# A change to a kernel

A Trainium2 kernel in raw Bass. Each change is traced through the code before it is run; then its result is given, and at the end why.

## The inputs

From the reference program:

~~~python
D_MODEL = 1024
BATCH = 1
SEQ = 256
DEPTH = 2
HEAD_DIM = 64
ROPE_THETA = 10000.0
Q_BLOCK = 128
LN_EPS = 1e-5
NSA_HEADS = 8
NSA_KV_HEADS = 2
NSA_GROUP = NSA_HEADS // NSA_KV_HEADS
CMP_BLOCK = 32
CMP_STRIDE = 16
CMP_HIDDEN = 2 * HEAD_DIM
SLC_BLOCK = 64
SLC_TOPN = 16
WINDOW = 512
FORCE_BONUS = 1.0e4
MOBA_HEADS = 8
MOBA_BLOCK = 256
MOBA_TOPK = 3
MOBA_Q_BLOCK = 32
SB_HEADS = 16
N_GROUPS = 4
EXPERTS_PER_GROUP = 4
N_EXPERTS = N_GROUPS * EXPERTS_PER_GROUP
TOPK_IN_GROUP = 2
EXPERT_HIDDEN = 256
DEEPNORM_ALPHA = float((2 * DEPTH) ** 0.25)
DEEPNORM_BETA = float((8 * DEPTH) ** -0.25)
N_EVEN = (DEPTH + 1) // 2
N_ODD = DEPTH // 2
NSA_Q_W = NSA_HEADS * HEAD_DIM
NSA_KV_W = NSA_KV_HEADS * HEAD_DIM
NSA_GATE_W = 3 * NSA_HEADS
MOBA_W = MOBA_HEADS * HEAD_DIM
EVEN_WIDTHS = (NSA_Q_W, NSA_KV_W, NSA_KV_W, NSA_KV_W, NSA_KV_W, NSA_KV_W, NSA_KV_W,
               NSA_GATE_W, MOBA_W, MOBA_W, MOBA_W)
EVEN_IN_W = sum(EVEN_WIDTHS)
EVEN_OUT_W = NSA_Q_W + MOBA_W
def setup_inputs(seed=0):
    out = dict(first_inputs(seed))
    for name, value in second_inputs(seed + 1).items():
        if name != "x":
            out[name + "_2"] = value
    return out
def setup_inputs(seed=0):
    import zlib
    import numpy as np
    out = dict(_drawn_inputs(seed))
    spreads = {}
    factors = {'nsa_cmp_pos_k': 34.641,
     'nsa_cmp_pos_v': 4.882,
     'moe_b_grp': 5.964,
     'moe_b_rt': 3.05,
     'gla_fwd_gate_b_2': 3.784,
     'gla_norm_w_2': 9.542,
     'router_group_b_2': 19.604,
     'router_expert_b_2': 4.121,
     'final_norm_w_2': 8.102,
     'norm2_w_2': 3.534}
    for name, (base, spread) in spreads.items():
        noise = np.random.default_rng([zlib.crc32(name.encode()), seed]).standard_normal(out[name].shape)
        drawn = base * np.exp(spread * noise) if base else spread * noise
        out[name] = __import__('jax').numpy.asarray(drawn.astype(out[name].dtype))
    for name, factor in factors.items():
        out[name] = (out[name] * factor).astype(out[name].dtype)
    return out
~~~

## The kernel

This version passes the check below. Parts that the changes do not touch are left out, as marked.

~~~python
import itertools
import numpy as np
import concourse.bass as bass
from concourse import mybir
from concourse.alu_op_type import AluOpType as ALU
from contextlib import ExitStack
F32 = mybir.dt.float32
I32 = mybir.dt.int32
ACT = mybir.ActivationFunctionType
AX = mybir.AxisListType.X
P = 128
S = 256
T = S // P
D = 1024
KT = D // P
HD = 64
HALF = HD // 2
CH = 512
# ... lines 19 to 29 left out
C_KC, C_VC, C_KS, C_VS, C_KW, C_VW, C_GA, C_QM, C_KM, C_VM = (
# ... lines 31 to 35 left out
GCH = 64
ROT = 8
MOE = [(4, 256, 2, 20), (4, 256, 2, 20), (8, 512, 8, 36)]
G = 4
CAP = [32, 32, 32]
SPLIT = [True, True, False]
SLOTS = [c * T if split else c for c, split in zip(CAP, SPLIT)]
NMOE = len(MOE)
ROUTER_COLS = [32, 32, 64]
# ... lines 45 to 81 left out
    count = (d <= 64).astype(float) + (d % 4 == 0) + (d % 16 == 0)
# ... lines 83 to 95 left out
UNITS = [m[2] // 2 for m in MOE]
PAIRS = [m[0] // 2 for m in MOE]
GATHERS = [KT * m[0] * n // CH for m, n in zip(MOE, SLOTS)]
# ... lines 99 to 136 left out
    kind, h = job
    return h % 4 if kind in ("slc", "win") else h // 2 + (4 if kind == "moba" else 0)
def job_tile(job):
    kind, h = job
    return h % 4 if kind in ("slc", "win") else h // 2 + 4
def job_half(job):
    kind, h = job
# ... lines 144 to 153 left out
def build(nc, a, out):
    ctx = ExitStack()
    with ctx:
        def sb(name, cols, dt=F32):
            return ctx.enter_context(nc.sbuf_tensor(name, [P, cols], dt))
        def sem(name):
            return ctx.enter_context(nc.semaphore(name))
        WEIGHTS = sb("weights", NSLOT * SLOT)
        CONSTS = sb("consts", CONST_W)
        X_ = sb("residual", T * D)
        XT_ = sb("x_transposed", KT * S)
        MIX = sb("mixed", T * D)
        NORM_ = sb("norm_params", 2 * 2 * D)
        PJ = sb("projected", 6208)
        QK = sb("heads_transposed", 14 * S)
        WK = sb("work", 4352)
        SMALL = sb("small_params", 2000)
        MISC = sb("misc", 2200)
        GATE_W = sb("gla_gate_w", 2 * S)
        POS_I = sb("positions", T, I32)
# ... lines 174 to 179 stand in the diff
        def const(name):
            o, n = CONST_AT[name]
            return CONSTS[:, o:o + n]
        ident = const("ident")
        X = X_[:, :].rearrange("p (t d) -> p t d", t=T)
        XT = XT_[:, :].rearrange("p (k s) -> p k s", k=KT)
# ... lines 186 to 202 left out
        router_b = [small(m[3]) for m in MOE]
        router_sums = small(4 * MOE[0][3])
        router_biased = small(KT * MOE[0][3])
        logit_parts = router_biased[:, 0:P]
        router_held = [small(KT * n).rearrange("p (k n) -> p k n", k=KT) for n in ROUTER_COLS]
# ... lines 208 to 216 left out
        veps, lnv, rstd, newton = (misc(8) for _ in range(4))
# ... lines 218 to 248 left out
        dve_step = sem("dve_step")
# ... lines 250 to 271 left out
        parts_ready = sem("parts_ready")
        logits_psum = sem("logits_psum")
        rexp_in = sem("rexp_in")
        rexp = sem("rexp")
        onehot_ready = sem("onehot_ready")
        rank_psum = sem("rank_psum")
# ... lines 278 to 284 left out
        acc_begun = sem("acc_begun")
        first_p_ready = sem("first_p_ready")
# ... lines 287 to 317 left out
        p_ready = sem("p_ready")
        pwT_psum = sem("pwT_psum")
        pwT_act = sem("pwT_act")
        pwT_dve = sem("pwT_dve")
        xc_psum = sem("xc_psum")
        xc_act = sem("xc_act")
        xc_dve = sem("xc_dve")
# ... lines 325 to 329 left out
        y1_psum = sem("y1_psum")
        xp_ready = sem("xp_ready")
        gate_w_cleared = sem("gate_w_cleared")
        extra_loaded = [sem("extra0_loaded"), sem("extra1_loaded")]
# ... lines 334 to 339 stand in the diff
        quarters_loaded = [sem(f"quarters{i}_loaded") for i in range(3)]
        part_psum = sem("part_psum")
        part_ready = sem("part_ready")
        square_ready = sem("square_ready")
# ... lines 344 to 377 left out
        def job_operands(job):
# ... lines 379 to 387 left out
            k, v, gate = (4, C_VS, 1) if kind == "slc" else (5, C_VW, 2)
# ... lines 389 to 402 left out
        W0, W1, W2, W3 = (WK[:, 1024 * i:1024 * (i + 1)] for i in range(4))
# ... lines 404 to 413 left out
        XC_COLS = max(KT * m[0] * n for m, n in zip(MOE, SLOTS))
        xcT = PJ[:, 0:XC_COLS]
        XT_KEPT = xcT[:, 0:KT * P].rearrange("p (k s) -> p k s", k=KT)
        XP = PJ[:, XC_COLS:XC_COLS + T * D].rearrange("p (t k c) -> p t k c", t=T, k=KT)
        PB, PW = QK[:, 0:512], QK[:, 512:1024]
        PWT = QK[:, 1024:1536].rearrange("p (a s) -> p a s", a=2)
        SPENT = CONST_W - 5 * CH
        EXTRA_PARTS = [[PJ[:, 4096:6144], QK[:, 1536:3584]],
# ... lines 422 to 444 left out
        HT = WK[:, 1024:1536]
        HT_TILE = [HT[:, 256 * i:256 * (i + 1)].rearrange("p (f s) -> p f s", f=2) for i in range(T)]
# ... lines 447 to 453 left out
        masked_, first_, second_, equal_, chosen_, weight_, left_ = (work(T * 32) for _ in range(7))
# ... lines 455 to 672 left out
        def _(pe):
# ... lines 674 to 690 left out
            def transpose_x(k, src, waits, then, between):
                for t in range(T):
                    waits(t)
                    transpose_tile(src, t)
                    if t == 0:
                        then(0)
                between()
                then(1)
            def keep_clock_up(n, bank, moving=const("count")):
                for _ in range(n):
                    mm(BANK[bank][:, :], ident, moving, start=True, stop=True)
# ... lines 702 to 776 left out
            def seed_sum(t, half):
                return mm(BANK[4 + 2 * t + half][:, :], ident, X[:, t, half * CH:(half + 1) * CH], start=True, stop=False)
            def counts(L):
                GE = G * MOE[L][0]
                A = [chosen_[:, t * GE:(t + 1) * GE] for t in range(T)]
                count = [COUNT_BANK[L][:, i * GE:(i + 1) * GE] for i in range(2)]
                if SPLIT[L]:
                    mm(count[0], const("ones"), A[0], start=True, stop=True)
                    mm(count[1], const("ones"), A[1], start=True, stop=True).then_inc(count_psum, 1)
# ... lines 786 to 814 stand in the diff
                    mm(BANK[1][:, 0:4 * MOE[0][3]], const("ones"), router_sums, start=True, stop=True).then_inc(router_psum, 1)
                out_part(n, 1, 0, 4)
                out_part(n, 0, 1, 7, kts)
                pe.wait_ge(x_raw, T * L + 1)
                transpose_tile(by_k(X), 0)
                out_part(n, 1, 1, 5, range(0, 1))
                pe.wait_ge(router_ready, 1)
                logits_by_part(0)
# ... lines 823 to 864 stand in the diff
                        if t and kt == KT - 1:
                            i.then_inc(part_psum, 1)
            def attention(jobs, first, pairs0, extras):
                dil = jobs[0][0] == "dil"
                pr_, pts = (PR, PTS) if dil else (AB_PR, AB_PTS)
                def scores(j):
# ... lines 871 to 875 left out
                    for t in range(T):
                        for b in range(2):
                            q, k, _, _ = job_operands(jobs[j + b])
                            keys = S if dil or t else P
                            col = t * (S if dil else P)
# ... lines 881 to 892 left out
                def values(j):
                    two = (j - 1, j)
                    kind, h = jobs[j - 1]
                    pair = job_pair(jobs[j]) + pairs0
                    ob = BANK[4 + pair % 2]
                    opens = first_of_pair(jobs, j - 1)
                    if opens and pair >= 2:
                        pe.wait_ge(o_copied, pair - 1)
# ... lines 901 to 909 left out
                    for t in range(T):
                        q0 = 0 if dil or t == 0 else P
                        k0 = t * S
# ... lines 913 to 1049 left out
            def moe(L):
                E, F, _, _ = MOE[L]
# ... lines 1052 to 1060 left out
                def gather(g, after_two=None):
                    pe.wait_ge(p_ready, (g + G * L) * 2 + 1)
                    per_bank = KT // gathers
                    for n in range(gathers):
                        if n >= 2:
                            pe.wait_ge((xc_act, xc_dve)[n % 2], (g * gathers + gather0) // 2 + n // 2 if isinstance(g, int)
                                       else g * (gathers // 2) + (gather0 // 2 + n // 2))
                        for j in range(per_bank):
                            kt = n * per_bank + j
                            to = BANK[2 + n % 2][:, j * W:(j + 1) * W]
                            for t in range(T):
                                place = PB[:, t * WP:(t + 1) * WP]
                                if SPLIT[L]:
                                    i = mm(to.rearrange("p (q t s) -> p q t s", t=T, s=cap)[:, :, t, :], XP[:, t, kt, :],
                                           place.rearrange("p (q s) -> p q s", s=cap), start=True, stop=True)
                                else:
                                    i = mm(to, XP[:, t, kt, :], place, start=t == 0, stop=t == T - 1)
                        i.then_inc(xc_psum, 1)
                        if n == 1 and after_two:
                            after_two()
# ... lines 1081 to 1093 left out
                def group(g, last):
# ... lines 1095 to 1097 left out
                    begun = isinstance(g, int) and g == 0
                    def load(kind, u):
                        i = (first_chunk(units, kind, u) - NSLOT) // 2
                        if first and 0 <= i < 3:
                            pe.wait_ge(quarters_loaded[i], 16 * 6)
                        for c in range(2):
                            n = chunk_no(L, first_chunk(units, kind, u) + c, last)
                            pe.wait_ge(slot_loaded[n % NSLOT], g * (16 * per_group // NSLOT) + loaded_value(n))
                        return [slot(n - 1), slot(n)]
# ... lines 1107 to 1111 left out
                    def hidden(kind, u):
# ... lines 1113 to 1115 left out
                        for e in range(per_chunk):
                            for kt in range(KT):
                                if (kind, u, e) == ("gate", 0, 0):
                                    rows_copied(kt)
                                for c in range(2):
                                    q = (u * per_chunk + e) * 2 + c
                                    col = e * KT * F + kt * F
# ... lines 1123 to 1128 left out
                    def hidden_T(u):
                        b = BANK[0 if u == units - 1 else 2]
                        pe.wait_ge(h_ready, g * units + (unit0 + u + 1))
                        for f in range(4):
                            step = F // P
                            ap = HB[:, (f // step) * F + f % step:(f // step + 1) * F:step]
                            i = nc.tensor.transpose(b[:, f * P:(f + 1) * P], ap, ident)
                        i.then_inc(hT_psum, 1)
                    def down(u, a, half):
# ... lines 1138 to 1147 left out
                        if a == SPLIT[L] and u == units - 1 and not last:
                            for s_ in (xc_act, xc_dve) if quads else ((xc_act, xc_dve)[half],):
                                pe.wait_ge(s_, g * (gathers // 2) + (gather0 // 2 + gathers))
                        n = chunk_no(L, first_chunk(units, "down", u), last)
                        step = F // P
                        hT = hidden_rows(L, u)
                        if SPLIT[L]:
                            for f in range(step):
                                for e in range(2):
                                    for c in range(2):
# ... lines 1158 to 1164 stand in the diff
                                if extra and u == units - 1:
                                    pe.wait_ge(last_quarter[f], 16 * 2)
                                sliced = extra and u == SLICE_UNIT and f < 2
                                if extra and u == SLICE_UNIT and f == 2:
                                    load("down", u)
                                for hh in range(2):
                                    for c in range(2):
                                        r0 = rows * ((u + hh) % 2) + n_slots * c
                                        col = f * D + hh * CH
# ... lines 1174 to 1187 left out
                    def down_of_tile(a, half):
# ... lines 1189 to 1193 left out
                        for f in range(2):
                            for q in range(4):
                                e, c = q // 2, q % 2
                                col = (e * 2 + f) * D + half * CH
                                i = mm(LAST_DOWN_BANK[a, half][cap * q:cap * (q + 1), :], HT_TILE[a][:, f, cap * q:cap * (q + 1)],
                                       early_weights(c, col // CH), start=f == 0, stop=f == 1)
                        if half == 0:
# ... lines 1201 to 1234 stand in the diff
                        hidden_of_tile("gate", 1, 4, KT, gate)
                        pe.wait_ge(pwT_act, g + (G * L + 1))
                        down_of_tile(0, 0)
                        down_of_tile(0, 1)
                        add_residual(L, 0, 0)
# ... lines 1240 to 1242 left out
                        hidden_of_tile("up", 1, 0, KT, up)
# ... lines 1244 to 1250 left out
                    def scatter_last(u):
                        for s_ in (y0_ready, y1_ready):
                            pe.wait_ge(s_, g * pairs + (pair0 + pairs))
# ... lines 1254 to 1258 left out
                    def scatter(u, a, half):
                        pair = u * pairs_per_unit + a
                        pe.wait_ge((y0_ready, y1_ready)[half], g * pairs + (pair0 + pair + 1))
                        if quads and pair % 2 == 0:
                            return
                        if pair == (1 if quads else 0):
                            pe.wait_ge(pwT_act, g + (G * L + 1))
                        if pair == 2 and half == 0 and not quads:
                            pe.wait_ge(pwT_dve, g + 1)
                        final = last and pair == pairs - 1
                        block = pair // 2 if quads else pair
                        for t in (a,) if SPLIT[L] else range(T):
                            w = PWT[:, 0, t * P:(t + 1) * P] if SPLIT[L] else PWT[:, block, t * P:(t + 1) * P]
                            i = mm(BANK[4 + 2 * t + half][:, :], w, YS[:, block % 2, half, :], start=L < 2 and begun,
                                   stop=last and (SPLIT[L] or final))
                        if half == 0 and last and SPLIT[L] and pair == 0:
                            i.then_inc(acc_half, 1)
                        if half == 1 and final:
# ... lines 1277 to 1282 stand in the diff
                    for u in range(units):
                        if u == 1 and first or u == 0 and L == 2 and not first:
                            for s_ in (xc_act, xc_dve):
                                pe.wait_ge(s_, g * (gathers // 2) + (gather0 // 2 + gathers // 2))
# ... lines 1287 to 1291 left out
                        if u == 0:
                            pe.wait_ge(p_ready, g * 2 + (2 * G * L + 2))
                            blocks = WP // P
                            for block in range(blocks):
# ... lines 1296 to 1298 left out
                                if block % 2 or block == blocks - 1:
                                    i.then_inc(pwT_psum, 1)
# ... lines 1301 to 1314 left out
                    pe.wait_ge(pwT_act, g + (G * L + 1))
# ... lines 1316 to 1338 left out
                with pe.If(flag > 0):
# ... lines 1340 to 1345 left out
                    step = F // P
# ... lines 1347 to 1546 left out
        def _(act):
            ac = nc.scalar.activation
            steps = [0]
            def link(i):
                steps[0] += 1
                i.then_inc(act_step, 1)
                act.wait_ge(act_step, steps[0])
            act.dma_start(CONSTS[:, 0:FIRST_CONSTS], a["constants"][:, 0:FIRST_CONSTS]).then_inc(first_consts_loaded, 16)
            def transpose_x(k, before_last=None):
                for b in range(3):
                    if b == 2 and before_last:
                        before_last()
                    t, h = b // 2, b % 2
                    act.wait_ge(xt_psum, 4 * k + b + 1)
                    ac(XT[:, 4 * h:4 * h + 4, t * P:(t + 1) * P], BANK[b][:, :].rearrange("p (k s) -> p k s", k=4), ACT.Copy).then_inc(xt_act, 1)
# ... lines 1562 to 1577 left out
            def rstd_from(k, tiles=range(T)):
                for t in tiles:
                    act.wait_ge(var_ready, root_no(k, t))
                    link(ac(lnv[:, t:t + 1], veps[:, t:t + 1], ACT.Ln))
                    ac(rstd[:, t:t + 1], lnv[:, t:t + 1], ACT.Exp, scale=-0.5).then_inc(rstd_ready, 1)
# ... lines 1583 to 1603 left out
            def take_moba_half(c, t):
                col = W_COL0[c]
# ... lines 1606 to 1646 left out
            def moe(L, k):
                n = NORM_OF_XT[k]
                def normalised(t):
                    act.wait_ge(scale_ready, T * L + t + 1)
                    ac(XP[:, t, :, :], X[:, t, :].rearrange("p (c k) -> p k c", k=KT), ACT.Identity,
# ... lines 1652 to 1660 stand in the diff
                    for i, w in enumerate((group_exp, gap_exp)):
# ... lines 1662 to 1678 stand in the diff
                rows = 2 * SLOTS[L]
                pwT_banks = -(-T * MOE[L][0] * CAP[L] // CH)
                pwT0 = G * sum(-(-T * m[0] * c // CH) for m, c in zip(MOE[:L], CAP[:L]))
                pwT_cols = min(T * MOE[L][0] * CAP[L], CH)
                def gathered_others():
                    for n in range(0, gathers, 2):
                        act.wait_ge(xc_psum, gather0 + n + 1)
# ... lines 1686 to 1688 left out
                        i.then_inc(xc_act, 1)
                def last_outputs(g, pair, bank):
                    act.wait_ge(early_psum, L + 1)
                    ac(YS[:, pair % 2, 1, :], bank[:, :], ACT.Copy).then_inc(y1_ready, 1)
                def outputs(g, pair, banks=DOWN_BANK):
                    act.wait_ge(y_psum, g * pairs + (pair0 + pair + 1))
                    r0 = rows * (pair % 2) if rows < P else 0
                    src = banks[pair, 0] if SPLIT[L] else BANK[2]
                    ac(YS[r0:r0 + rows, (pair // 2 if rows < P else pair) % 2, 0, :], src[r0:r0 + rows, :], ACT.Copy).then_inc(y0_ready, 1)
                def last_group_by_tile(g):
                    act.wait_ge(tile0_psum, 3 * L + 1)
                    ac(SG[:, 0:CH // 2], BANK[0][:, 0:CH // 2], ACT.Silu).then_inc(tile0_silu, 1)
                    act.wait_ge(pwT_psum, g * pwT_banks + (pwT0 + 1))
                    ac(PWT[:, 0, :], BANK[2][:, 0:S], ACT.Copy).then_inc(pwT_act, 1)
                    act.wait_ge(chunk_done, g * per_group + (chunk_no(L, first_chunk(units, "gate", 0), True) + 2))
# ... lines 1704 to 1711 left out
                def group(g, last):
# ... lines 1713 to 1715 left out
                    act.wait_ge(pwT_psum, g * pwT_banks + (pwT0 + 1))
# ... lines 1717 to 1851 left out
        def _(dve):
# ... lines 1853 to 1855 left out
            def link(i):
                steps[0] += 1
                i.then_inc(dve_step, 1)
                dve.wait_ge(dve_step, steps[0])
            def transpose_x(k):
                dve.wait_ge(xt_psum, 4 * k + 4)
                cp(XT[:, 4:8, P:S], BANK[3][:, :].rearrange("p (k s) -> p k s", k=4)).then_inc(xt_dve, 1)
# ... lines 1863 to 1879 left out
            def normalise(k, kind, dst, t, from_psum=False, before_last=None):
# ... lines 1881 to 1892 left out
                else:
                    for cols in (slice(0, CH), slice(CH, D)) if from_psum else (slice(0, D),):
                        src = BANK[4 + 2 * t + cols.start // CH][:, :] if from_psum else X[:, t, cols]
                        to = XP[:, t, :, :].rearrange("p k c -> p c k") if dst is None else dst[:, t, cols]
# ... lines 1897 to 1908 left out
            def router_inputs(L):
                NR = MOE[L][3]
# ... lines 1911 to 1924 left out
            def fold_norm():
                dve.wait_ge(router_psum, 1)
                for L in range(2):
                    NR = MOE[L][3]
# ... lines 1929 to 1937 left out
            def add_second_half(L, t, n, alpha, k, kind):
                dve.wait_ge(*((out_psum, 2 * L + 2) if t == 0 else (chunk_done, n + 2)))
                c = X[:, t, CH:D]
                stt(c, c, alpha, BANK[4 + t][:, :], ALU.mult, ALU.add).then_inc(x_raw, 1)
# ... lines 1942 to 1944 left out
            def scale_of(L, t, k, kind):
                dve.wait_ge(rstd_ready, root_no(k, t))
                sharpen(rstd[:, t:t + 1], veps[:, t:t + 1], newton[:, t:t + 1])
                if kind == "layer":
                    stt(shift[:, t:t + 1], mean_var[:, t, 0:1], -1.0, rstd[:, t:t + 1], ALU.mult, ALU.mult).then_inc(scale_ready, 1)
# ... lines 1950 to 1952 left out
            def in_order_of_place(L, dst, src, t):
                units = UNITS[L]
                GE = G * MOE[L][0]
# ... lines 1956 to 1958 left out
            def choose(L, t):
                E, NR, cap = MOE[L][0], MOE[L][3], CAP[L]
                GE, WP = G * E, E * cap
                tile = lambda w, n: w[:, t * n:(t + 1) * n]
                by_group = lambda w: tile(w, GE).rearrange("p (g e) -> p g e", g=G)
                lg = tile(rlog, NR)
                tie = const("descend")
# ... lines 1966 to 1974 stand in the diff
                link(stt(masked, tile(group_other, G).unsqueeze(2).to_broadcast([P, G, E]), -BIG,
                         lg[:, G:NR].rearrange("p (g e) -> p g e", g=G), ALU.mult, ALU.add))
                link(nc.vector.reduce_max(max1[:, t:t + 1], tile(masked_, GE), AX))
                link(stt(equal, masked, max1[:, t:t + 1], tie_e, ALU.is_equal, ALU.mult, accum_out=tie_sum_t))
                link(ts(tile(first_, GE), tile(equal_, GE), 2.0, tie_sum_t, ALU.mult, ALU.is_gt))
                link(stt(tile(masked_, GE), tile(first_, GE), -BIG, tile(masked_, GE), ALU.mult, ALU.add))
                link(nc.vector.reduce_max(max2[:, t:t + 1], tile(masked_, GE), AX))
                link(stt(equal, masked, max2[:, t:t + 1], tie_e, ALU.is_equal, ALU.mult, accum_out=tie_sum_t))
                link(ts(tile(second_, GE), tile(equal_, GE), 2.0, tie_sum_t, ALU.mult, ALU.is_gt))
                tt(tile(chosen_, GE), tile(first_, GE), tile(second_, GE), ALU.add).then_inc(onehot_ready, 1)
                dve.wait_ge(onehot_ready, T * L + t + 1)
                far = equal_
# ... lines 1987 to 1993 stand in the diff
                    rank = rank.rearrange("p (g u c) -> p g u c", g=G, c=2)
                tt(d, rank, s_, ALU.add).then_inc(place_ready, 1)
                dve.wait_ge(place_ready, T * L + t + 1)
                tt(PB[:, t * WP:(t + 1) * WP].rearrange("p (n s) -> p n s", s=cap), const("iota")[:, 0:cap].unsqueeze(1).to_broadcast([P, E, cap]),
                   place_[:, t * E:(t + 1) * E].unsqueeze(2).to_broadcast([P, E, cap]), ALU.is_equal).then_inc(first_p_ready, 1)
# ... lines 1999 to 2062 left out
            for v, (b, col) in enumerate(((2, S), (3, 0))):
                dve.wait_ge(qt_psum, 3 + v)
                for h in range(2):
                    for half in range(2):
                        n = NC16 - half
                        rows = slice(HD * half, HD * half + HD)
# ... lines 2069 to 2087 left out
            def attention(jobs, first, pairs0, extras):
# ... lines 2089 to 2109 left out
                for s in range(len(jobs) + 5):
# ... lines 2111 to 2125 left out
                    if s >= 5 and last_of_pair(jobs, s - 5):
                        j = s - 5
                        pair = job_pair(jobs[j]) + pairs0
# ... lines 2129 to 2175 left out
            def moe(L, k, norms):
                E, F, _, NR = MOE[L]
                units, pairs, gathers = UNITS[L], PAIRS[L], GATHERS[L]
                n0, per_group = N_MOE[L], 6 * units
                unit0, pair0, gather0 = G * sum(UNITS[:L]), G * sum(PAIRS[:L]), G * sum(GATHERS[:L])
                cap, n_slots, split = CAP[L], SLOTS[L], SPLIT[L]
                WP = E * cap
                rows = 2 * n_slots
                W = E * n_slots
# ... lines 2185 to 2191 left out
                def one_hot(g):
                    view = lambda w: w[:, 0:T * WP].rearrange("p (n s) -> p n s", s=cap)
                    at = lambda w: w[:, 0:T * G * E].rearrange("p (g n) -> p g n", g=G)[:, bass.ds(g, 1), :].rearrange(
                        "p o n -> p (o n)").unsqueeze(2).to_broadcast([P, T * E, cap])
                    places = const("iota")[:, 0:cap].unsqueeze(1).to_broadcast([P, T * E, cap])
                    tt(view(PB), places, at(place_), ALU.is_equal).then_inc(p_ready, 1)
                    return lambda: (dve.wait_ge(p_ready, g * 2 + (2 * G * L + 1)),
# ... lines 2199 to 2210 stand in the diff
                def first_rows():
                    dve.wait_ge(part_psum, 1)
                    for h in range(2):
                        tt(xcT[:, 0:KT * W].rearrange("p (k s) -> p k s", k=KT)[:, 4 * h:4 * h + 4, 0:rows],
# ... lines 2215 to 2221 stand in the diff
                dve.wait_ge(rexp, 2 * L + 1)
                link(nc.vector.reduce_sum(group_sum, by_tile(group_exp, G), AX))
                dve.wait_ge(rexp, 2 * L + 2)
                link(ts(weight1, gap_exp, 1.0, None, ALU.add))
                link(tt(weight1, weight1, group_sum, ALU.mult))
                link(nc.vector.reciprocal(weight1, weight1))
                link(tt(weight2, weight1, gap_exp, ALU.mult))
                GE = G * E
                link(tt(by_tile(first_, GE), by_tile(first_, GE), weight1.unsqueeze(2).to_broadcast([P, T, GE]), ALU.mult))
                link(tt(by_tile(second_, GE), by_tile(second_, GE), weight2.unsqueeze(2).to_broadcast([P, T, GE]), ALU.mult))
                link(tt(weight_[:, 0:T * GE], first_[:, 0:T * GE], second_[:, 0:T * GE], ALU.add))
                for t in range(T):
# ... lines 2234 to 2240 stand in the diff
                    link(ts(over_f[:, 0:1], over_f[:, 0:1], float(cap), None, ALU.is_gt))
                    cp(OVER_I[:, 0:1], over_f[:, 0:1]).then_inc(over_ready, 1)
                if L == 2:
                    find_overflow()
                dve.wait_ge(first_p_ready, T * (L + 1))
                tt(view(PW), view(PB), weight_by_place_[:, 0:T * E].unsqueeze(2).to_broadcast([P, T * E, cap]), ALU.mult).then_inc(p_ready, 2)
                if L < 2:
                    dve.wait_ge(xp_ready, T * (L + 1))
                    dve.wait_ge(norm_loaded[0], NORM_VALUE[2 * L])
                    for t in range(T):
                        link(stt(X[:, t, :], X[:, t, :], mean_var[:, t, 0:1], NORM[:, 0, 0, :], ALU.subtract, ALU.mult))
                        stt(X[:, t, :], X[:, t, :], rstd[:, t:t + 1], NORM[:, 0, 1, :], ALU.mult, ALU.add).then_inc(normed, 1)
                    find_overflow()
                def gathered_others():
                    for n in range(1, gathers, 2):
                        dve.wait_ge(xc_psum, gather0 + n + 1)
# ... lines 2257 to 2259 left out
                        i.then_inc(xc_dve, 1)
                def outputs(g, pair, last=False, banks=DOWN_BANK):
                    if L == 2 and last and pair < 2:
                        dve.wait_ge(extra_psum, pair + 1)
                    elif pair % (pairs // units) == pairs // units - 1:
                        dve.wait_ge(chunk_done, g * per_group + (chunk_no(L, first_chunk(units, "down", pair * units // pairs), last) + 2))
# ... lines 2266 to 2270 left out
                    cp(YS[r0:r0 + rows, (pair // 2 if rows < P else pair) % 2, 1, :], src[from0:from0 + rows, :]).then_inc(y1_ready, 1)
                def transposed(g, u):
                    dve.wait_ge(hT_psum, g * units + (unit0 + u + 1))
                    by_f = lambda w: w.rearrange("p (f s) -> p f s", f=4)
                    cp(hidden_rows(L, u), by_f(BANK[0 if u == units - 1 else 2][:, :])[:, :, 0:rows]).then_inc(hT_ready, 1)
# ... lines 2276 to 2560 left out
~~~

## The check

Each version is built for the chip and then run in the instruction-level simulator with its race detector on. The run must end, and the outputs must be finite and agree with the reference within bounds. A version can fail by a data race, a semaphore race, a deadlock, NaN or inf, wrong values, a read of memory that it has not written, or a refusal by the build. The simulator fills memory that was never written with NaN and refuses most reads of bytes that still belong to an earlier tile.

## Change 1, to the kernel above

~~~diff
--- before.py
+++ after.py
@@ -174,6 +174,9 @@
         OVER_I = sb("overflow", 1, I32)
         BANKS = ctx.enter_context(nc.psum_tensor("bank", [P, 8 * CH], F32))
         BANK = [BANKS[:, i * CH:(i + 1) * CH] for i in range(8)]
+        ROWS0_BANKS = (4, 5, 6, 7)
+        RANKS = (BANK[4][:, S:CH], BANK[4][:, S:CH], BANK[1])
+        LOGITS = ((BANK[0], BANK[2]), (BANK[0], BANK[2]), (BANK[0], BANK[0]))
         COUNT_BANK = (BANK[5], BANK[5], BANK[3])
         DOWN_BANK = {(0, 0): BANK[1], (0, 1): BANK[0], (1, 0): BANK[2], (1, 1): BANK[3]}
         LAST_DOWN_BANK = {(0, 0): BANK[2], (0, 1): BANK[3], (1, 0): BANK[1], (1, 1): BANK[0]}
@@ -334,6 +337,8 @@
         extra_psum = sem("extra_psum")
         early_loaded = sem("early_loaded")
         early_psum = sem("early_psum")
+        rows0_psum = sem("rows0_psum")
+        rows0_ready = sem("rows0_ready")
         slices_loaded = sem("slices_loaded")
         quarter_free = sem("quarter_free")
         last_quarter = [sem(f"last_quarter{f}") for f in range(4)]
@@ -786,29 +791,29 @@
                 else:
                     mm(count[0], const("ones"), A[0], start=True, stop=False)
                     mm(count[0], const("ones"), A[1], start=False, stop=True).then_inc(count_psum, 1)
+            def ranks(L, t):
+                GE = G * MOE[L][0]
+                A = [chosen_[:, i * GE:(i + 1) * GE] for i in range(T)]
+                rank = [RANKS[L][:, i * GE:(i + 1) * GE] for i in range(2)]
+                pe.wait_ge(onehot_ready, T * L + t + 1)
+                if t and not SPLIT[L]:
+                    mm(rank[1], const("ones"), A[0], start=True, stop=False)
+                mm(rank[t], const("before"), A[t], start=t == 0 or SPLIT[L], stop=True).then_inc(rank_psum, 1)
             def out_and_route(L, k, n, kts):
                 GE, NR = G * MOE[L][0], MOE[L][3]
-                A = [chosen_[:, t * GE:(t + 1) * GE] for t in range(T)]
-                rank = [BANK[1][:, i * GE:(i + 1) * GE] for i in range(2)]
-                count = [COUNT_BANK[L][:, i * GE:(i + 1) * GE] for i in range(2)]
                 cols = ROUTER_COLS[L]
                 tiles = P // cols
                 def logits_by_part(t):
                     for kt in range(KT):
                         xt_copied(k, t, kt)
                         r = cols * (kt % tiles)
-                        i = mm(BANK[0][r:r + cols, t * P:(t + 1) * P], router_held[L][:, kt, :], XT[:, kt, t * P:(t + 1) * P],
+                        i = mm(LOGITS[L][t][r:r + cols, t * P:(t + 1) * P], router_held[L][:, kt, :], XT[:, kt, t * P:(t + 1) * P],
                                start=kt < tiles, stop=kt >= KT - tiles)
                     i.then_inc(parts_psum, 1)
                 def logits(t):
                     pe.wait_ge(parts_ready, T * L + t + 1)
-                    mm(BANK[0][:, S + t * 64:S + t * 64 + NR], logit_parts, const("quarters" if cols == 32 else "halves")[:, 0:NR],
+                    mm(LOGITS[L][t][:, S + t * 64:S + t * 64 + NR], logit_parts, const("quarters" if cols == 32 else "halves")[:, 0:NR],
                        start=True, stop=True).then_inc(logits_psum, 1)
-                def ranks(t):
-                    pe.wait_ge(onehot_ready, T * L + t + 1)
-                    if t and not SPLIT[L]:
-                        mm(rank[1], const("ones"), A[0], start=True, stop=False)
-                    mm(rank[t], const("before"), A[t], start=t == 0 or SPLIT[L], stop=True).then_inc(rank_psum, 1)
                 out_part(n, 0, 0, 6, kts)
                 if L == 0:
                     pe.wait_ge(router_sums_ready, 1)
@@ -823,42 +828,44 @@
                 out_part(n, 1, 1, 5, range(1, 2))
                 logits(0)
                 out_part(n, 1, 1, 5, range(2, 6))
-                ranks(0)
+                ranks(L, 0)
                 out_part(n, 1, 1, 5, range(6, KT))
                 if L == 2:
                     seed_sum(0, 0)
                 else:
-                    first_gather(L, 0, range(4, KT))
+                    rows_of_tile0(L, range(4, KT))
                 pe.wait_ge(x_raw, T * L + 2)
                 transpose_tile(by_k(X), 1)
                 logits_by_part(1)
-                if L == 2:
-                    seed_sum(0, 1)
+                if L < 2:
+                    rows_of_tile0(L, range(0, 4))
                     logits(1)
-                    seed_sum(1, 0)
-                    first_gather(L, 0)
-                else:
-                    first_gather(L, 0, range(0, 2))
-                    logits(1)
-                    first_gather(L, 0, range(2, 4))
-                    keep_clock_up(2, 4)
-                ranks(1)
-                if L == 2:
-                    seed_sum(1, 1).then_inc(acc_begun, 1)
+                    return
+                seed_sum(0, 1)
+                logits(1)
+                seed_sum(1, 0)
+                first_gather(L, 0)
+                keep_clock_up(1, 3, X[:, 0, 0:CH])
+                ranks(L, 1)
+                seed_sum(1, 1).then_inc(acc_begun, 1)
                 first_gather(L, 1)
-                if L == 2:
-                    counts(L)
+                counts(L)
             FIRST_BANKS = (2, 3, 6, 7)
-            def first_gather(L, t, kts=range(KT)):
-                E, W, cap = MOE[L][0], MOE[L][0] * SLOTS[L], CAP[L]
-                WP, rows = E * cap, 2 * SLOTS[L]
+            def rows_of_tile0(L, kts):
+                pe.wait_ge(xp_ready, T * L + 1)
+                pe.wait_ge(first_p_ready, T * L + 1)
+                for kt in kts:
+                    i = mm(BANK[ROWS0_BANKS[kt // 2]][:, kt % 2 * P:(kt % 2 + 1) * P], XP[:, 0, kt, :], PB[:, 0:P], start=True, stop=True)
+                    if kt % 2:
+                        i.then_inc(rows0_psum, 1)
+            def first_gather(L, t):
+                WP, rows = MOE[L][0] * CAP[L], 2 * SLOTS[L]
                 pe.wait_ge(xp_ready, T * L + t + 1)
                 pe.wait_ge(first_p_ready, T * L + t + 1)
-                for kt in kts:
+                for kt in range(KT):
                     if SPLIT[L]:
-                        to = BANK[FIRST_BANKS[kt // 2]][:, kt % 2 * W:(kt % 2 + 1) * W].rearrange("p (q t s) -> p q t s", t=T, s=cap)[:, :, t, :]
-                        i = mm(to, XP[:, t, kt, :], PB[:, t * WP:(t + 1) * WP].rearrange("p (q s) -> p q s", s=cap), start=True, stop=True)
-                        if t and kt % 2:
+                        i = mm(BANK[FIRST_BANKS[kt // 2]][:, kt % 2 * P:(kt % 2 + 1) * P], XP[:, t, kt, :], PB[:, t * WP:(t + 1) * WP], start=True, stop=True)
+                        if kt % 2:
                             i.then_inc(xc_psum, 1)
                     else:
                         i = mm(BANK[2][:, kt * rows:(kt + 1) * rows], XP[:, t, kt, :], PB[:, t * WP:t * WP + rows], start=t == 0 and kt == 0, stop=t == 1 and kt == KT - 1)
@@ -1158,7 +1165,8 @@
                                         q = 2 * e + c
                                         s0 = n_slots * c + cap * a
                                         col = (e * step + f) * D + half * CH
-                                        i = mm(DOWN_BANK[a, half][cap * q:cap * (q + 1), :], hT[:, e * step + f, s0:s0 + cap],
+                                        held = HT_TILE[a][:, f, cap * q:cap * (q + 1)] if begun else hT[:, e * step + f, s0:s0 + cap]
+                                        i = mm(DOWN_BANK[a, half][cap * q:cap * (q + 1), :], held,
                                                slot(n + c)[:, col:col + CH], start=f == 0, stop=f == step - 1)
                         else:
                             for f in range(step):
@@ -1201,34 +1209,60 @@
                             i.then_inc(y_psum, 1)
                         else:
                             i.then_inc(y1_psum if a == 0 else early_psum, 1)
-                    def hidden_of_tile(kind, a, k0, k1, w):
+                    def hidden_of_tile(kind, a, k0, k1, w, first_kt=0):
                         bank, o = BANK[0 if kind == "gate" else 1], a * F
+                        last_kt = (first_kt - 1) % KT
                         for kt in range(k0, k1):
-                            if kind == "gate" and a == 0:
+                            if kind == "gate" and a == begun:
                                 rows_copied(kt)
+                            elif kind == "gate" and begun and kt % 2 == 0:
+                                pe.wait_ge(rows0_ready, 4 * L + (kt - 4) % KT // 2 + 1)
                             for q in range(4):
                                 e, c = q // 2, q % 2
                                 col = e * KT * F + kt * F
                                 i = mm(bank[cap * q:cap * (q + 1), o:o + F], x[:, kt, q * n_slots + cap * a:q * n_slots + cap * (a + 1)],
-                                       w[c][:, col:col + F], start=kt == 0, stop=kt == KT - 1)
+                                       w[c][:, col:col + F], start=kt == first_kt, stop=kt == last_kt)
                                 if kt == KT - 1 and a and q >= 2:
                                     i.then_inc(chunk_done, 1)
-                        if k1 == KT and a == 0:
+                        if k1 == KT and a == 0 and last:
                             i.then_inc(tile0_psum, 1)
                     def hidden_T_of_tile(a):
                         pe.wait_ge(*((tile0_hidden, 2 * L + 1) if a == 0 else (h_ready, g + (unit0 + 1))))
                         for f in range(2):
                             i = nc.tensor.transpose(BANK[0 if a else 3][:, f * P:(f + 1) * P], HB[:, a * F + f:(a + 1) * F:2], ident)
                         i.then_inc(hT_psum if a else tile0_psum, 1)
+                    def transposed_weights():
+                        pe.wait_ge(p_ready, g * 2 + (2 * G * L + 2))
+                        for t in range(T):
+                            i = nc.tensor.transpose(BANK[2][:, t * P:(t + 1) * P], PW[:, t * WP:t * WP + P], ident)
+                        i.then_inc(pwT_psum, 1)
+                    def first_group_by_tile():
+                        gate = load("gate", 0)
+                        hidden_of_tile("gate", 0, 4, KT, gate, 4)
+                        hidden_of_tile("gate", 0, 0, 4, gate, 4)
+                        ranks(L, 1)
+                        up = load("up", 0)
+                        hidden_of_tile("up", 0, 0, 2, up)
+                        first_gather(L, 1)
+                        hidden_of_tile("up", 0, 2, KT, up)
+                        hidden_of_tile("gate", 1, 0, KT, gate)
+                        counts(L)
+                        transposed_weights()
+                        hidden_of_tile("up", 1, 0, KT, up)
+                        pe.wait_ge(pwT_act, g + (G * L + 1))
+                        gather(g + 1, lambda: hidden_T(0))
+                        for a in range(T):
+                            for half in range(2):
+                                down(0, a, half)
+                        for a in range(T):
+                            for half in range(2):
+                                scatter(0, a, half)
                     def last_group_by_tile():
                         gate = load("gate", 0)
                         hidden_of_tile("gate", 0, 0, KT, gate)
                         up = load("up", 0)
                         hidden_of_tile("up", 0, 0, KT, up)
-                        pe.wait_ge(p_ready, g * 2 + (2 * G * L + 2))
-                        for t in range(T):
-                            i = nc.tensor.transpose(BANK[2][:, t * P:(t + 1) * P], PW[:, t * WP:t * WP + P], ident)
-                        i.then_inc(pwT_psum, 1)
+                        transposed_weights()
                         pe.wait_ge(tile0_silu, L + 1)
                         hidden_of_tile("gate", 1, 0, 4, gate)
                         hidden_T_of_tile(0)
@@ -1277,6 +1311,9 @@
                             i.then_inc(acc_ready, 1 if SPLIT[L] else 2)
                         elif half == 1 and last and SPLIT[L]:
                             i.then_inc(acc_ready, 1)
+                    if begun and SPLIT[L]:
+                        first_group_by_tile()
+                        return
                     if last and SPLIT[L]:
                         last_group_by_tile()
                         return
@@ -1652,9 +1689,22 @@
                        scale=rstd[:, t:t + 1], bias=shift[:, t:t + 1]).then_inc(xp_ready, 1)
                 def scaled_rows(dst, src, kt):
                     return ac(dst, src, ACT.Identity, scale=feature_g[L][:, kt:kt + 1], bias=feature_b[L][:, kt:kt + 1])
+                def rows_of_tile0(pairs):
+                    W0 = MOE[L][0] * SLOTS[L]
+                    for pair in pairs:
+                        act.wait_ge(rows0_psum, 4 * L + (pair - 2) % 4 + 1)
+                        for kt in (2 * pair, 2 * pair + 1):
+                            i = scaled_rows(xcT[:, kt * W0:(kt + 1) * W0].rearrange("p (q t s) -> p q t s", t=T, s=CAP[L])[:, :, 0, :],
+                                            BANK[ROWS0_BANKS[pair]][:, kt % 2 * P:(kt % 2 + 1) * P].rearrange("p (q s) -> p q s", s=CAP[L]), kt)
+                        i.then_inc(rows0_ready, 1)
                 rstd_from(n, (0,))
-                transpose_x(k, lambda: normalised(0))
-                rstd_from(n, (1,))
+                if L < 2:
+                    transpose_x(k, lambda: (normalised(0), rows_of_tile0((2, 3))))
+                    rstd_from(n, (1,))
+                    rows_of_tile0((0, 1))
+                else:
+                    transpose_x(k, lambda: normalised(0))
+                    rstd_from(n, (1,))
                 normalised(1)
                 act.wait_ge(router_ready, 1)
                 def softmax_weights():
@@ -1662,17 +1712,25 @@
                         act.wait_ge(rexp_in, L * 2 + i + 1)
                         ac(w, w, ACT.Exp).then_inc(rexp, 1)
                 W = MOE[L][0] * SLOTS[L]
-                def gathered(g, banks=(2, 2)):
+                def gathered(g):
                     for n in range(0, gathers, 2):
                         act.wait_ge(xc_psum, g * gathers + (gather0 + n + 1))
                         for j in range(KT // gathers):
                             kt = n * (KT // gathers) + j
-                            i = scaled_rows(xcT[:, kt * W:(kt + 1) * W], BANK[banks[n // 2]][:, j * W:(j + 1) * W], kt)
+                            i = scaled_rows(xcT[:, kt * W:(kt + 1) * W], BANK[2][:, j * W:(j + 1) * W], kt)
+                        i.then_inc(xc_act, 1)
+                def rows_of_tile1():
+                    for n in (0, 2):
+                        act.wait_ge(xc_psum, gather0 + n + 1)
+                        for j in range(2):
+                            kt = 2 * n + j
+                            i = scaled_rows(xcT[:, kt * W:(kt + 1) * W].rearrange("p (q t s) -> p q t s", t=T, s=CAP[L])[:, :, 1, :],
+                                            BANK[(2, 6)[n // 2]][:, j * P:(j + 1) * P].rearrange("p (q s) -> p q s", s=CAP[L]), kt)
                         i.then_inc(xc_act, 1)
                 units, pairs, gathers = UNITS[L], PAIRS[L], GATHERS[L]
                 unit0, pair0, gather0 = G * sum(UNITS[:L]), G * sum(PAIRS[:L]), G * sum(GATHERS[:L])
                 if L < 2:
-                    gathered(0, (2, 6))
+                    rows_of_tile1()
                 softmax_weights()
                 nc.scalar.preload_act_table(ACT.Silu)
                 n0, per_group = N_MOE[L], 6 * units
@@ -1966,9 +2024,9 @@
                 tie_e = tie[:, 0:E].unsqueeze(1).to_broadcast([P, G, E])
                 tie_sum_t = tie_sum[:, t:t + 1]
                 dve.wait_ge(parts_psum, T * L + t + 1)
-                cp(logit_parts, BANK[0][:, t * P:(t + 1) * P]).then_inc(parts_ready, 1)
+                cp(logit_parts, LOGITS[L][t][:, t * P:(t + 1) * P]).then_inc(parts_ready, 1)
                 dve.wait_ge(logits_psum, T * L + t + 1)
-                link(stt(lg, BANK[0][:, S + t * 64:S + t * 64 + NR], rstd[:, t:t + 1], router_b[L], ALU.mult, ALU.add))
+                link(stt(lg, LOGITS[L][t][:, S + t * 64:S + t * 64 + NR], rstd[:, t:t + 1], router_b[L], ALU.mult, ALU.add))
                 first_max(lg[:, 0:G], group_max, tile(group_equal, G), tie[:, 0:G], t)
                 link(ts(tile(group_other, G), tile(group_equal, G), 2.0, tie_sum_t, ALU.mult, ALU.is_le))
                 masked, equal = by_group(masked_), by_group(equal_)
@@ -1987,7 +2045,7 @@
                 link(ts(tile(far, GE), tile(chosen_, GE), -4096.0, 4096.0, ALU.mult, ALU.add))
                 dve.wait_ge(rank_psum, T * L + t + 1)
                 d, s_ = in_order_of_place(L, place_, far, t)
-                rank = BANK[1][:, t * GE:(t + 1) * GE]
+                rank = RANKS[L][:, t * GE:(t + 1) * GE]
                 if UNITS[L] == 1:
                     rank = rank.rearrange("p (g c e) -> p g e c", g=G, c=2)
                 else:
@@ -2199,12 +2257,20 @@
                                     tt(view(PW), view(PB), at(weight_by_place_), ALU.mult).then_inc(p_ready, 1))
                 def scaled_rows(dst, src, kt):
                     return ts(dst, src, feature_g[L][:, kt:kt + 1], feature_b[L][:, kt:kt + 1], ALU.mult, ALU.add)
-                def gathered(g, after_one=None, banks=(3, 3)):
+                def rows_of_tile1():
+                    for n in (1, 3):
+                        dve.wait_ge(xc_psum, gather0 + n + 1)
+                        for j in range(2):
+                            kt = 2 * n + j
+                            i = scaled_rows(xcT[:, kt * W:(kt + 1) * W].rearrange("p (q t s) -> p q t s", t=T, s=cap)[:, :, 1, :],
+                                            BANK[(3, 7)[n // 2]][:, j * P:(j + 1) * P].rearrange("p (q s) -> p q s", s=cap), kt)
+                        i.then_inc(xc_dve, 1)
+                def gathered(g, after_one=None):
                     for n in range(1, gathers, 2):
                         dve.wait_ge(xc_psum, g * gathers + (gather0 + n + 1))
                         for j in range(KT // gathers):
                             kt = n * (KT // gathers) + j
-                            i = scaled_rows(xcT[:, kt * W:(kt + 1) * W], BANK[banks[n // 2]][:, j * W:(j + 1) * W], kt)
+                            i = scaled_rows(xcT[:, kt * W:(kt + 1) * W], BANK[3][:, j * W:(j + 1) * W], kt)
                         i.then_inc(xc_dve, 1)
                         if n == 1 and after_one:
                             after_one()
@@ -2215,7 +2281,7 @@
                            BANK[2][:, 4 * h * rows:4 * (h + 1) * rows].rearrange("p (k s) -> p k s", k=4),
                            feature_g[L][:, 4 * h:4 * h + 4].unsqueeze(2).to_broadcast([P, 4, rows]), ALU.mult).then_inc(part_ready, 1)
                 if L < 2:
-                    gathered(0, None, (3, 7))
+                    rows_of_tile1()
                 else:
                     first_rows()
                 view = lambda w: w[:, 0:T * WP].rearrange("p (n s) -> p n s", s=cap)
@@ -2234,7 +2300,7 @@
                     d, s_ = in_order_of_place(L, weight_by_place_, weight_, t)
                     i = cp(d, s_)
                 link(i)
-                stt(left_[:, 0:T * GE], BANK[1][:, 0:T * GE], float(cap), weight_[:, 0:T * GE], ALU.is_ge, ALU.mult)
+                stt(left_[:, 0:T * GE], RANKS[L][:, 0:T * GE], float(cap), weight_[:, 0:T * GE], ALU.is_ge, ALU.mult)
                 def find_overflow():
                     dve.wait_ge(count_psum, L + 1)
                     link(nc.vector.reduce_max(over_f[:, 0:1], COUNT_BANK[L][:, 0:(2 if split else 1) * GE], AX))
~~~

### Trace

1. Hunks in order.
 - Names: `ROWS0_BANKS` (4..7), `RANKS` (bank 4 columns 256:512 for L<2, bank 1 for L=2), `LOGITS` (banks 0 and 2 for L<2); new semaphores `rows0_psum`, `rows0_ready`.
 - PE routing: `ranks` lifted out; L<2 now ends after `logits(1)`; L=2 gains `keep_clock_up(1, 3, X[:, 0, 0:CH])`.
 - `rows_of_tile0` on PE; `first_gather` simplified.
 - `down` reads `HT_TILE` when `begun`; `hidden_of_tile` gains `first_kt`; `first_group_by_tile` added.
 - ACT: `rows_of_tile0` inside `transpose_x`, `rows_of_tile1`. DVE: `rows_of_tile1`, logits and ranks moved.

2. Does `ranks(L, 0)` hit bank 4 while DVE still needs it? `add_second_half` reads `BANK[4 + t]` and then increments `x_raw`; PE waited for `x_raw` T*L+1 before transposing tile 0. With GE=16 the ranks occupy columns 256:272 and 272:288. The read of the projection is over.

3. Do the early rows fit their banks? The first call has kt 4..7, so `ROWS0_BANKS[2]` and `[3]`, banks 6 and 7. The removed call wrote the same two banks at the same point behind the same `first_p_ready` and `xp_ready` waits. The second call has kt 0..3, banks 4 and 5, after `x_raw` T*L+2, so bank 5's projection has been read. The start flag there clears bank 4's bits, but the rank data at 256: stays, since the Trainium skill's PSUM page says only bits are cleared. No rank group is open.

4. Semaphore values for L=0. PE order of `rows0_psum`: bank 6→1, 7→2, 4→3, 5→4. ACT waits for `(pair - 2) % 4 + 1`: pair 2→1, 3→2, 0→3, 1→4. PE waits for `rows0_ready` at `(kt - 4) % KT // 2 + 1`: kt 4→1, 6→2, 0→3, 2→4. For L=1 each side adds 4. All agree.

5. Can ACT stall the ring by waiting inside `transpose_x` before its third copy? It needs `rows0_psum` 1 and 2. PE issues those before `transpose_tile(by_k(X), 1)`, and they need `xp_ready` (ACT, just issued) and `first_p_ready` 1 (DVE, from `choose(L, 0)`, whose rstd came from the preceding `rstd_from(n, (0,))`). Pairs 0 and 1 need only `logits_by_part(1)`, hence ACT's third copy, already done. No cycle.

6. `scaled_rows` on ACT now uses `feature_g` before `act.wait_ge(router_ready, 1)`. Is that read early? PE executes `pe.wait_ge(router_ready, 1)` before `logits_by_part(0)`, and `rows0_psum` follows it; the order is carried through.

7. Bank 2 for tile 1's logits. It held the transpose of tile 1, h=0. The first matmul there follows `xt_copied(k, 1, 0)`, which covers ACT's copy. DVE reads the parts, increments `parts_ready`, then PE writes column 320 on. `first_gather(L, 1)` reuses bank 2 after `first_p_ready` T*L+2, which DVE issues after both reads.

8. `first_group_by_tile`, L=0. Gate tile 0 runs kt 4..7, 0..3 with start at 4 and `last_kt` = 3. Its columns 0:256 of bank 0 collide with no pending read: tile 0 logits were consumed before `first_p_ready`. By its end `rows0_ready` is 4, so ACT has left banks 4..7. `ranks(L, 1)` then writes bank 4 at 272, safe against ACT. `first_gather(L, 1)` writes 2, 3, 6, 7 with four `xc_psum` increments; ACT takes n=0,2 and DVE n=1,3, two increments each, matching `gathers` = 4.

9. Gate tile 1: `a == begun` is `1 == True`, so `rows_copied(kt)` runs. Its start clears bank 0's bits while tile 0's sum is complete. Up tile 0 is likewise complete before up tile 1. `chunk_done` gets two from gate a=1 and two from up a=1; `tile0_psum` is held back by `and last`, keeping `3 * L + 1` valid.

10. `counts(L)` writes bank 5 after ACT's pair 1 was read; both one-hots were waited for in `ranks`. `transposed_weights` writes bank 2 after gate 1's `rows_copied`, and waits p_ready 2. Does DVE reach 2 without `counts`? The PW instruction precedes `find_overflow` for L<2. It does.

11. `gather(1)` waits p_ready 3; bank 2 is released by the `pwT_act` wait, bank 3 by `rows_copied`. Its n=2 waits xc_act (4+0)//2+1 = 3, given by ACT after n=0. `hidden_T(0)` runs after n=1. `down` at a=1 waits for 4 on both, which `gather(1)` supplies.

12. Layout: hidden rows are `cap * q`, columns `a * F`. `hidden_T` block f takes `HB` columns `(f // 2) * 256 + f % 2` step 2, so block 2a+f; `HT_TILE[a][:, f]` is column 256a+128f, the same block if `hidden_rows` is the plain view of `HT`, whose line is left out. Slots `cap*q` match `q = 2 * e + c`.

13. Scatter opens bank 4 with start while DVE's `left_` reads ranks there? PE passed p_ready 2, issued by DVE after `left_`; the Trainium skill calls the DVE queue strict FIFO. Bank 5, holding counts, is opened after `y1_ready`, a DVE increment after `find_overflow`. Closed.

14. L=2's `keep_clock_up` writes bank 3, whose tile 1 transpose was awaited in `logits_by_part(1)`; later `counts` writes it on PE too. X tile 0 is also read by `seed_sum`.

15. ACT writes `xcT` (PJ 0:2048) earlier than before. XP in PJ 2048:4096 is already rewritten at that stage, and PE's attention reads precede `rows0_psum`. Uses of `XT_KEPT` and the placement of `work` tiles against SG are left out.

16. No fault follows from the printed lines. The riskiest new access is `ranks(L, 1)` into bank 4 near ACT's row copies, closed by `rows0_ready` reaching 4L+4 in gate tile 0. A pass is forecast, with the unseen layout lines as residual risk.

Verdict before the run: it passes the check (chance of passing: 77 in 100).

### Result

The version passed the check. It also gave the right result on a Trainium2 chip.

## Why change 1 passed

A near version failed with a data race:

~~~text
PsumBankConflict: PSUM bank conflict (core 0): DVE READ(bank) and the earlier PE WRITE(bank) both use PSUM bank 0, partitions 0-31, and nothing orders them: the earlier instruction is PE instruction #469 and engine DVE is only synchronized with PE instructions through #460.
Prior Instruction I-1392 :  PE Matmult wait:S[rows0_ready]>=2 out=[dt.float32@bank_set:[[4096, 32], [1, 256]]] in=[dt.float32@weights_set+13824:[[24576, 128], [1, 256]], dt.float32@projected_set+1536:[[6208, 128], [1, 32]]] start_tensor_calc=False stop_tensor_calc=False tile_size=(128, 32) tile_position=(0, 0) 
[cut]
~~~

From that version to this one (the hunks that bear on the fault; 3 others are left out):

~~~diff
--- before.py
+++ after.py
@@ -176,4 +176,6 @@
         BANK = [BANKS[:, i * CH:(i + 1) * CH] for i in range(8)]
         ROWS0_BANKS = (4, 5, 6, 7)
+        RANKS = (BANK[4][:, S:CH], BANK[4][:, S:CH], BANK[1])
+        LOGITS = ((BANK[0], BANK[2]), (BANK[0], BANK[2]), (BANK[0], BANK[0]))
         COUNT_BANK = (BANK[5], BANK[5], BANK[3])
         DOWN_BANK = {(0, 0): BANK[1], (0, 1): BANK[0], (1, 0): BANK[2], (1, 1): BANK[3]}
@@ -806,10 +808,10 @@
                         xt_copied(k, t, kt)
                         r = cols * (kt % tiles)
-                        i = mm(BANK[0][r:r + cols, t * P:(t + 1) * P], router_held[L][:, kt, :], XT[:, kt, t * P:(t + 1) * P],
+                        i = mm(LOGITS[L][t][r:r + cols, t * P:(t + 1) * P], router_held[L][:, kt, :], XT[:, kt, t * P:(t + 1) * P],
                                start=kt < tiles, stop=kt >= KT - tiles)
                     i.then_inc(parts_psum, 1)
                 def logits(t):
                     pe.wait_ge(parts_ready, T * L + t + 1)
-                    mm(BANK[0][:, S + t * 64:S + t * 64 + NR], logit_parts, const("quarters" if cols == 32 else "halves")[:, 0:NR],
+                    mm(LOGITS[L][t][:, S + t * 64:S + t * 64 + NR], logit_parts, const("quarters" if cols == 32 else "halves")[:, 0:NR],
                        start=True, stop=True).then_inc(logits_psum, 1)
                 out_part(n, 0, 0, 6, kts)
@@ -2023,7 +2025,7 @@
                 tie_sum_t = tie_sum[:, t:t + 1]
                 dve.wait_ge(parts_psum, T * L + t + 1)
-                cp(logit_parts, BANK[0][:, t * P:(t + 1) * P]).then_inc(parts_ready, 1)
+                cp(logit_parts, LOGITS[L][t][:, t * P:(t + 1) * P]).then_inc(parts_ready, 1)
                 dve.wait_ge(logits_psum, T * L + t + 1)
-                link(stt(lg, BANK[0][:, S + t * 64:S + t * 64 + NR], rstd[:, t:t + 1], router_b[L], ALU.mult, ALU.add))
+                link(stt(lg, LOGITS[L][t][:, S + t * 64:S + t * 64 + NR], rstd[:, t:t + 1], router_b[L], ALU.mult, ALU.add))
                 first_max(lg[:, 0:G], group_max, tile(group_equal, G), tie[:, 0:G], t)
                 link(ts(tile(group_other, G), tile(group_equal, G), 2.0, tie_sum_t, ALU.mult, ALU.is_le))
~~~

`first_group_by_tile` starts gate tile 0 straight after `logits(1)`, before `ranks(L, 1)` makes PE wait for DVE's tile 1 one-hot. DVE may then still be reading tile 1's logits. `LOGITS` puts them in `BANK[2]`, while gate tile 0 writes `BANK[0]`. Tile 0's logits, still in bank 0, were read before `first_p_ready`, which `rows_of_tile0` awaits. Bank 2 is next written by `first_gather(L, 1)`, behind tile 1's `first_p_ready`.

The near version had both tiles' logits in bank 0. Its message names PE #469, a write of 256 bank 0 columns with `rows0_ready` >= 2: gate tile 0, kt 6, q 0. DVE was synchronised through #460. With `logits(1)` as #460, kt 4 and 5 take eight matmuls and #469 is the ninth. So the DVE read is likely the `stt(lg, ...)` after `logits_psum`; the message does not name it. `rows0_ready` comes from ACT and does not cover DVE's read.

Before change 1, `first_gather(L, 1)` and its tile 1 `first_p_ready` wait preceded group 0's gate matmuls. The rule comes from the message and the PSUM skill page: two engines on one bank and quadrant must be ordered.

The trace in hindsight. The forecast was right. Steps 7 and 8 decided it: tile 1's logits in bank 2 freed by `first_p_ready` T*L+2, and gate tile 0 in bank 0 after tile 0's logits were consumed.

Step 5 is incomplete: "need only `logits_by_part(1)`, hence ACT's third copy" omits DVE's `cp(XT[:, 4:8, P:S]`, which fills kt 4 to 7 of tile 1. The simulator pass settles that no deadlock arises.

Steps 7, 10 and 11 rest on left-out `xt_copied` or `rows_copied`, step 12 on `hidden_rows`, step 15 on left-out layouts; the pass settles those doubts for the paths that the simulator ran. Step 15 overstates what `XP` holds by then: ACT's `rows_of_tile0` calls follow `normalised(0)` but precede `normalised(1)`, so only tile 0's half, PJ 2048:3072, has been rewritten. Step 16 ranked bank 4 riskiest, whereas the near version's recorded failure was in bank 0.

To carry over. When matmuls are moved ahead of a wait on another engine, list each PSUM bank they write and find that engine's last read of the bank; a wait on a third engine covers it only if that engine's signal itself follows the read, and disjoint columns do not remove the need.
